# A change to a kernel

A Trainium2 kernel in raw Bass. Each change is traced through the code before it is run; then its result is given, and at the end why.

## The inputs

From the reference program:

~~~python
D_MODEL = 1024
BATCH = 1
SEQ = 1024
DEPTH = 1
DEC_BATCH = 8
DEC_SEQ = 8
PAST_LEN = 1024
PAGE_SIZE = 128
D_MIX = D_MODEL
H_DIFF = 4
QK_HEAD_DIM = D_MIX // 16
V_HEAD_DIM = 2 * QK_HEAD_DIM
DIFF_WIDTH = H_DIFF * V_HEAD_DIM
A_GROUPS = 4
A_WIDTH = D_MIX - DIFF_WIDTH
A_GROUP_DIM = A_WIDTH // A_GROUPS
CHUNK = 128
Q_COLS = H_DIFF * 2 * QK_HEAD_DIM
K_COLS = Q_COLS
V_COLS = DIFF_WIDTH
IN_COLS = Q_COLS + K_COLS + V_COLS + 2 * A_WIDTH
D_FF = 11 * D_MODEL // 4
CONV_W = 3
REL_BUCKETS = 32
REL_MAX_EXACT = REL_BUCKETS // 2
REL_MAX_DIST = 128
Q_BLOCK = 128
NORM_EPS = 1e-6
SUBLN_EPS = 1e-5
NEG_INF = -1e30
kernel_name = "hymba_diffattn_chunkmlp_convffn_step"
_drawn_inputs = setup_inputs
def setup_inputs(seed: int = 0) -> dict:
    key = jax.random.key(seed)
    ks = jax.random.split(key, 32)
    f = jnp.float32
    n_pages = PAST_LEN // PAGE_SIZE
    n_pool = (DEC_BATCH * n_pages * 5) // 4
    def nrm(k, shape, scale=1.0):
        return jax.random.normal(k, shape, f) * scale
    def gain(k, shape):
        return 1.0 + 0.05 * jax.random.normal(k, shape, f)
    page_table = jax.random.permutation(ks[5], n_pool)[:DEC_BATCH * n_pages]
    page_table = page_table.reshape(DEC_BATCH, n_pages).astype(jnp.int32)
    return {
        "x_prompt": nrm(ks[0], (BATCH, SEQ, D_MODEL)),
        "x_sample": nrm(ks[1], (DEC_BATCH, DEC_SEQ, D_MODEL)),
        "cache_k": nrm(ks[2], (DEPTH, n_pool, PAGE_SIZE, H_DIFF, 2 * QK_HEAD_DIM)),
        "cache_v": nrm(ks[3], (DEPTH, n_pool, PAGE_SIZE, H_DIFF, V_HEAD_DIM)),
        "state_conv": nrm(ks[4], (DEPTH, DEC_BATCH, CONV_W - 1, 2 * D_FF)),
        "page_table": page_table,
        "rel_bias": nrm(ks[6], (REL_BUCKETS, H_DIFF), 0.5),
        "norm_mix_pre": gain(ks[7], (DEPTH, D_MODEL)),
        "norm_mix_post": gain(ks[8], (DEPTH, D_MODEL)),
        "norm_ffn_pre": gain(ks[9], (DEPTH, D_MODEL)),
        "norm_ffn_post": gain(ks[10], (DEPTH, D_MODEL)),
        "w_in": nrm(ks[11], (DEPTH, D_MODEL, IN_COLS), D_MODEL ** -0.5),
        "lambda_q1": nrm(ks[12], (DEPTH, QK_HEAD_DIM), 0.1),
        "lambda_k1": nrm(ks[13], (DEPTH, QK_HEAD_DIM), 0.1),
        "lambda_q2": nrm(ks[14], (DEPTH, QK_HEAD_DIM), 0.1),
        "lambda_k2": nrm(ks[15], (DEPTH, QK_HEAD_DIM), 0.1),
        "subln_gain": gain(ks[16], (DEPTH, V_HEAD_DIM)),
        "sgu_ln_gain": gain(ks[17], (DEPTH, A_WIDTH)),
        "sgu_ln_bias": nrm(ks[18], (DEPTH, A_WIDTH), 0.02),
        "w_spatial": nrm(ks[19], (DEPTH, A_GROUPS, CHUNK, CHUNK), CHUNK ** -0.5),
        "b_spatial": 1.0 + nrm(ks[20], (DEPTH, A_GROUPS, CHUNK), 0.02),
        "w_out": nrm(ks[21], (DEPTH, D_MIX, D_MODEL), D_MIX ** -0.5),
        "w_up": nrm(ks[22], (DEPTH, D_MODEL, 2 * D_FF), D_MODEL ** -0.5),
        "conv_w": nrm(ks[23], (DEPTH, CONV_W, 2 * D_FF), CONV_W ** -0.5),
        "conv_b": nrm(ks[24], (DEPTH, 2 * D_FF), 0.02),
        "w_down": nrm(ks[25], (DEPTH, D_FF, D_MODEL), D_FF ** -0.5),
    }
def setup_inputs(seed=0):
    import zlib
    import numpy as np
    out = dict(_drawn_inputs(seed))
    spreads = {}
    factors = {'lambda_q2': 64.0,
     'sgu_ln_bias': 2.993,
     'b_spatial': 15.268,
     'conv_b': 3.468,
     'lambda_q1': 4.275,
     'subln_gain': 5.384}
    for name, (base, spread) in spreads.items():
        noise = np.random.default_rng([zlib.crc32(name.encode()), seed]).standard_normal(out[name].shape)
        drawn = base * np.exp(spread * noise) if base else spread * noise
        out[name] = __import__('jax').numpy.asarray(drawn.astype(out[name].dtype))
    for name, factor in factors.items():
        out[name] = (out[name] * factor).astype(out[name].dtype)
    return out
~~~

## The kernel

This version passes the check below. Parts that the changes do not touch are left out, as marked.

~~~python
import math
from contextlib import ExitStack
import numpy as np
import concourse.bass as bass
from concourse import mybir
ALU = mybir.AluOpType
ACT = mybir.ActivationFunctionType
AX = mybir.AxisListType
F32 = mybir.dt.float32
F32R = mybir.dt.float32r
I32 = mybir.dt.int32
P = 128
D = 1024
KD = D // P
SEQ = 1024
QB = SEQ // P
# ... lines 17 to 22 left out
H, DH, DV = 4, 64, 128
# ... lines 24 to 36 left out
def cols(s):
    return slice(NS + P * s, NS + P * (s + 1)) if s < STEPS - 1 else slice(0, NS)
def wide(s):
    return cols(s) if s < STEPS - 1 else slice(0, P)
# ... lines 41 to 46 left out
def bucket_lines():
    dist = 2 * P - 1 - np.arange(LINE)
    table = np.zeros((BUCKETS + 1, LINE), np.float32)
    for x, d in enumerate(dist):
# ... lines 51 to 72 left out
def _program(ctx, nc, x_prompt, x_sample, cache_k, cache_v, state_conv, page_table, rel_bias,
# ... lines 74 to 79 left out
    def at(name, offset, shape, dt=F32):
        return nc.alloc_sbuf_tensor_at(name, shape, dt, offset=BASE + offset)
# ... lines 82 to 84 left out
        def put(self, name, shape, dt=F32):
# ... lines 86 to 148 left out
    sq, sk = (at(n, 2 * ACT_BYTES + 1024 + 1024 * i, [P, H, NS]) for i, n in enumerate(("sq", "sk")))
# ... lines 150 to 157 left out
    k_tok = [at(f"k_tok{i}", a + 4096 * (i % 3), [P, 2, 512]) for i, a in enumerate(3 * [R0] + 3 * [R2 - STEPS * AW * 4])]
# ... lines 159 to 178 left out
    early = Region(R1, R2)
    rel_sb = early.put("rel_sb", [BUCKETS, H])
    rel_rep = early.put("rel_rep", [P, H, P])
    lines_sb = early.put("lines_sb", [P, LINE])
    line_out = early.put("line_out", [P, H, LINE])
    lam_in = early.put("lam_in", [P, 4, DH])
    lam_prod = early.put("lam_prod", [P, 2, DH])
# ... lines 186 to 217 left out
    wo_raw = [at(f"wo_raw{k}", a, [P, D]) for k, a in enumerate(wo_place)]
    wo_lo = [at(f"wo_lo{k}", a, [P, D], F32R) for k, a in enumerate(wo_place)]
# ... lines 220 to 263 left out
    PS = ctx.enter_context(nc.psum_tensor("PS", [P, 8, 512], F32))
# ... lines 265 to 316 left out
    score_ready = sem("score_ready")
    nmax_ready = sem("nmax_ready")
    prob_ready = sem("prob_ready")
    mix_ready = sem("mix_ready")
    turn_ready = sem("turn_ready")
# ... lines 322 to 337 left out
    CHUNKS = [slice(CW * c, CW * (c + 1)) for c in range(3)]
    KEPT = [slice(CW * c, min(CW * (c + 1), NTOK)) for c in range(3)]
# ... lines 340 to 342 left out
    for g, (kind, half) in enumerate(GROUPS):
# ... lines 344 to 370 left out
    for n, job in enumerate(jobs):
        first_of.setdefault(job[1], n)
    last_k_took = max(took[n][1] for n, job in enumerate(jobs) if job[0] == "k")
    last_gate = max(n for n, job in enumerate(jobs) if job[0] == "gate")
    n_u_done = max(took[n][1] for n, job in enumerate(jobs) if job[0] == "u")
    NSTEP = H * QB
# ... lines 377 to 385 left out
    def wide_step(i):
        return width(i) > 4
    def second_bank(i):
        return i in (1, 3, QB + 3, 2 * QB + 3)
    def banks_used(i):
        return {0, 1} if wide_step(i) else {1} if second_bank(i) else {0}
    def last_user(i, b):
        return max((j for j in range(i) if b in banks_used(j)), default=-1)
    def early(i):
        return last_user(i, 1 if second_bank(i) else 0) < i - 1
    JOINED = (QB, 2 * QB)
    PARTED = (4, QB + 4, 2 * QB + 4)
    def bank_user(i, b):
        return last_user(i - 1 if i - 1 in JOINED else i, b)
    def late_exponent(i):
        return i % 4 == 3 and i < 2 * QB + 4
    def wides_before(i):
        return sum(wide_step(j) for j in range(i))
    def score_from(i):
        return P if width(i) == 5 or i - 1 in JOINED else 512 if second_bank(i) else 0
# ... lines 406 to 508 left out
    def jobs_of(g):
        return [n for n, job in enumerate(jobs) if job[1] == g]
    PAIR_AT = [jobs_of(k + 1)[j * len(jobs_of(k + 1)) // len(pairs)] for k, pairs in enumerate(PAIR_SETS) for j in range(len(pairs))]
# ... lines 512 to 530 left out
    PIECES = [slice(4, 6), slice(0, 4), slice(6, KD)]
# ... lines 532 to 543 left out
    LAST_TILES = [STEPS - 1] + list(range(STEPS - 1))
# ... lines 545 to 551 left out
    LAST_PIECES = [(0, slice(0, 512)), (1, slice(512, 768)), (6, slice(768, D))]
# ... lines 553 to 591 left out
    def dve_split_w(dve, g, halves=(0, 1)):
        for p in [2 * g + a for a in halves]:
            ks = slice(4 * (p % 2), 4 * (p % 2) + 4)
# ... lines 595 to 598 left out
    def _(sp):
        for s in range(STEPS):
# ... lines 601 to 608 left out
            if s == 2:
                sp.dma_start(pages[:], page_table.rearrange("b n -> (b n)").rearrange("(a n) -> a n", a=1)).then_inc(setup_loaded, 16)
                for i, lam in enumerate((lambda_q1, lambda_q2, lambda_k1, lambda_k2)):
                    sp.dma_start(lam_in[:, i, :], lam[0:1, :].to_broadcast([P, DH])).then_inc(setup_loaded, 16)
# ... lines 613 to 617 left out
            if s == 5:
                sp.dma_start(ws_nat[:], w_spatial[0].rearrange("g t s -> t g s")).then_inc(gate_loaded, 16)
                sp.wait_ge(const_ready, 6)
                for b in range(NB):
                    o = slice(DS * b, DS * (b + 1))
# ... lines 623 to 683 left out
        v_jobs = [n for n, job in enumerate(jobs) if job[0] == "v"]
        for i, n in enumerate(v_jobs):
# ... lines 686 to 760 left out
        for j, q in enumerate(STATES_FIRST):
# ... lines 762 to 764 left out
        for j, q in enumerate(STATES_LAST):
# ... lines 766 to 775 left out
    def _(act):
# ... lines 777 to 836 left out
        for n, (kind, g, half, f, c) in enumerate(jobs):
# ... lines 838 to 844 left out
        last_q_took = max(took[n][1] for n, job in enumerate(jobs) if job[0] == "q")
# ... lines 846 to 851 left out
        def exponent(i, m):
# ... lines 853 to 859 left out
            nc.scalar.activation(dst, score_cols(i, m), ACT.Exp, scale=-1.0, bias=nmax[:, i % 4, m:m + 1],
                                 accum_out=prob_sum[:, i % 4, m:m + 1]).then_inc(prob_ready, 1)
        def take_turned(i):
            for t in range(turns(i)):
# ... lines 864 to 867 left out
                w = slice(512 * t, min(512 * (t + 1), P * width(i)))
                nc.scalar.copy(at_sb[:, i % 2, w], PS[:, ring_bank("turn", at_turn), 0:w.stop - w.start]).then_inc(at_taken, 1)
        def out_square(i):
            act.wait_ge(o_ready, i + 1)
            if i >= 1:
                act.wait_ge(osq_ready, i)
            nc.scalar.activation(PS[:, out_bank(i), DV:2 * DV], PS[:, out_bank(i), 0:DV], ACT.Square,
                                 scale=precip[:, i % 4, 0:1], accum_out=o_ssq[:, i % 4:i % 4 + 1]).then_inc(osq_ready, 1)
# ... lines 876 to 878 left out
            bank = ring_bank("out", g) if g < NSTEP // OB - 1 else 0
            nc.scalar.copy(res[:, g * OB // QB, c0:c0 + P * OB], PS[:, bank, :]).then_inc(ot_taken, 1)
        def own_exponent():
            act.wait_ge(omax_ready, 1)
            for pr in range(NB // 2):
                nc.scalar.activation(own[:, pr, :], own[:, pr, :], ACT.Exp, bias=part_nmax[:, pr, 2:3],
                                     accum_out=part_sum[:, pr, 2:3]).then_inc(oprob_ready, 1)
        def smp_exponent(pr, c):
            act.wait_ge(smax_ready, 2 * pr + c + 1)
            if pr == 1 or (pr >= 2 and c == 1):
                act.wait_ge(sat_ready, 2 * pr)
            elif pr == 3:
                act.wait_ge(sat_ready, 2 * pr - 2)
            nc.scalar.activation(s_prob[pr][c][:], PS[:, SMP_BANK, :], ACT.Exp, bias=part_nmax[:, pr, c:c + 1],
                                 accum_out=part_sum[:, pr, c:c + 1]).then_inc(sprob_ready, 1)
        def part_exponent(pr):
            act.wait_ge(snmax_ready, pr + 1)
            nc.scalar.activation(part_exp[:, pr, :], part_nmax[:, pr, :], ACT.Exp, scale=-1.0,
                                 bias=smp_nmax[:, pr:pr + 1]).then_inc(sexp_ready, 1)
        def smp_take(pr):
            act.wait_ge(sat_ready, 2 * pr + 1)
            if pr >= 1:
                act.wait_ge(pv_ready, 2 * pr)
            nc.scalar.copy(s_at[:], PS[:, AT_BANK, :].rearrange("p (n c) -> p n c", n=NPAGE)).then_inc(sat_taken, 1)
            act.wait_ge(sat_ready, 2 * pr + 2)
            nc.scalar.copy(s_own[:], PS[0:NS, PV_BANK, OWN_AT:OWN_AT + NS]).then_inc(sat_taken, 1)
        def split_ahead(t, piece=0):
            if t == 0 and piece == 0:
                act.wait_ge(gated_kept, AG)
                act.wait_ge(sscore_ready, 2 * (2 * NB - 2) + 2)
                act.wait_ge(turn_ready, turns_before(NSTEP - 3))
            if t == 0 and piece == 1:
                act.wait_ge(sscore_ready, 4 * NB)
                act.wait_ge(ot_taken, NSTEP // OB - 1)
            if t == 0 and piece == 2:
                act.wait_ge(turn_ready, turns_before(NSTEP - 2))
                act.wait_ge(sat_ready, 2 * (NB // 2 - 1))
            if t == 1:
                act.wait_ge(turn_ready, turns_before(NSTEP))
            if t == OB:
                act.wait_ge(ot_taken, NSTEP // OB)
            if t == STEPS - 1:
                act.wait_ge(sout_ready, 2)
            s, ks = TILES[t], PIECES[piece] if t == 0 else slice(0, KD)
            nc.scalar.copy(act_lo[:, ks, cols(s)], res[:, ks, cols(s)]).then_inc(ahead_ready, 1)
        def split_place(t, piece=0):
            s, ks = TILES[t], PIECES[piece] if t == 0 else slice(0, KD)
            act.wait_ge(rest_ready, ready_split(t, piece))
            nc.scalar.copy(act_hi[:, ks, cols(s)], res[:, ks, cols(s)]).then_inc(act_ready, 1)
        def split_w_out(k):
            act.wait_ge(wo_loaded[k // 6], 16 * (6 if k < 6 else 2))
            if k == WO_SPLIT[0]:
                act.wait_ge(rows_stored, 16 * STEPS)
            if k < 4:
                act.wait_ge(o_ready, NSTEP - 2 * k)
            elif k < 6:
                act.wait_ge(sscore_ready, 2)
            else:
                act.wait_ge(mix_ready, NSTEP)
                act.wait_ge(o_ready, NSTEP - 1)
            nc.scalar.copy(wo_hi[:, k, :], wo_raw[k][:]).then_inc(wo_hi_ready, 1)
        act.wait_ge(job_ready, len(jobs))
# ... lines 941 to 948 stand in the diff
                take_turned(i - 2)
            if i >= 1 and late_exponent(i - 1) and i % 8 == 0:
                smp_exponent((i - 1) // 8, 1)
                part_exponent((i - 1) // 8)
            if i == NSTEP - 3:
                split_w_out(4)
            if i == NSTEP - 2:
                split_w_out(2)
            if i == NSTEP - 1:
                split_place(0, 0)
            if i % OB == 3 and i >= 7:
# ... lines 960 to 965 stand in the diff
            if i == 1:
                own_exponent()
            if i in SMP_STEP:
                smp_take(SMP_STEP.index(i))
            if i % 4 == 3 and i < NSTEP - 1 and not late_exponent(i):
                smp_exponent(i // 8, i // 4 % 2)
                if i % 8 == 7:
                    part_exponent(i // 8)
            if i == NSTEP - 4:
                split_w_out(3)
                split_w_out(5)
            if i == NSTEP - 2:
                split_ahead(0, 0)
        split_ahead(0, 2)
        take_turned(NSTEP - 2)
        split_place(0, 1)
        split_w_out(1)
        out_square(NSTEP - 3)
        smp_exponent(NB // 2 - 1, 1)
        part_exponent(NB // 2 - 1)
        split_w_out(6)
        split_place(0, 2)
        take_turned(NSTEP - 1)
        split_w_out(7)
        out_square(NSTEP - 2)
        out_square(NSTEP - 1)
        split_w_out(0)
        split_ahead(1)
        split_place(1)
        smp_take(NB // 2 - 1)
        take_out(NSTEP // OB - 1)
        split_ahead(2)
        def x2_hi(t):
            for h in range(2):
                act.wait_ge(xt_ready, 2 * STEPS + 2 * t + h + 1)
                src = PS[:, turn_bank(t, h), :].rearrange("p (k t) -> p k t", k=4)[:, :, 0:rows(t)]
                nc.scalar.copy(act_hi[:, 4 * h:4 * h + 4, cols(TILES[t])], src).then_inc(xt_hi_ready, 1)
        def wu_hi_first(half):
            act.wait_ge(wo_used, 1)
            act.wait_ge(w_loaded[half], UP_BASE + 16)
            nc.scalar.copy(wu_hi[:, half], wu_raw[:, half]).then_inc(wu_hi_ready, 1)
        for t in range(STEPS):
            r, j = rows(t), Y_BANK[t % 2]
            if t + 2 < STEPS:
                split_place(t + 2)
            if t + 3 < STEPS:
                split_ahead(t + 3)
            act.wait_ge(y_ready, t + 1)
            if t == 0:
                act.wait_ge(pv_ready, NB)
            if t >= 1:
                act.wait_ge(ssq_ready, STEPS + t)
            y = PS[0:r, j:j + 2, :].rearrange("p a b -> p (a b)")
            if t == STEPS - 1:
                act.wait_ge(xmid_ready, t - 1)
                nc.scalar.copy(y_nrm[NS:P, 0, :], PS[NS:P, j:j + 2, :].rearrange("p a b -> p (a b)")).then_inc(ycopy_ready, 1)
                x2_hi(t - 2)
                act.wait_ge(half_added, 1)
                y = y_nrm[0:r, 0, :]
            nc.scalar.activation(junk2[0:r, :], y, ACT.Square, accum_out=ssq2[0:r, t:t + 1]).then_inc(yssq_ready, 1)
            if t == STEPS - 2:
                wu_hi_first(0)
# ... lines 1028 to 1101 left out
        for j, q in enumerate(STATES_FIRST):
# ... lines 1103 to 1111 left out
        for t, pos in enumerate(NORM_POS[:STEPS - 1]):
# ... lines 1113 to 1123 left out
        for p, (bank, cs) in enumerate(LAST_PIECES):
# ... lines 1125 to 1127 left out
        for j, q in enumerate(STATES_LAST):
# ... lines 1129 to 1133 left out
        for p, (bank, cs) in enumerate(LAST_PIECES):
# ... lines 1135 to 1138 left out
    def _(pool):
# ... lines 1140 to 1160 left out
        for i, w in enumerate((wsT, wbT)):
# ... lines 1162 to 1184 left out
        for i in range(NSTEP):
            c = slice(i % 4, i % 4 + 1)
# ... lines 1187 to 1195 left out
        def root2(src, mean, dst, t, src_sem, n, done_sem):
            r, c = rows(t), slice(t, t + 1)
# ... lines 1198 to 1201 left out
        for t in range(STEPS):
            root2(ssq2, mean_sq2, rstd2, t, yssq_ready, t + 1, yrstd_ready)
            root2(ssq3, mean_sq3, rstd3, t, ssq_ready, STEPS + t + 1, rstd_ready)
            if t == 0:
                for g in range(2):
                    pool.wait_ge(smean_ready, g + 1)
                    c = slice(4 * g, 4 * g + 4)
# ... lines 1209 to 1237 left out
        for t, pos in enumerate(NORM_POS[:STEPS - 1]):
# ... lines 1239 to 1241 left out
            r, c = rows(s), slice(s, s + 1)
# ... lines 1243 to 1247 left out
        c = slice(STEPS - 2, STEPS - 1)
# ... lines 1249 to 1255 left out
    def _(dve):
# ... lines 1257 to 1281 left out
        for s in range(STEPS):
# ... lines 1283 to 1289 left out
            cs = slice(512 if s == 0 else 0, D)
# ... lines 1291 to 1328 left out
        def far_max(i, m):
            dve.wait_ge(first_ready, 2 * wides_before(i) + m + 1)
            nc.vector.tensor_reduce(far_min[:, i % 4, m:m + 1], score_cols(i, m)[:, 0:edge(i)], AX.X, ALU.min).then_inc(far_ready, 1)
        def near_max(i, m):
            h, w = i // QB, P * width(i)
            dve.wait_ge(score_ready, 2 * (i + 1 if i in JOINED else i) + m + 1)
            if wide_step(i):
                dve.wait_ge(far_ready, 2 * wides_before(i) + m + 1)
            c = edge(i) if wide_step(i) else 0
            near = score_cols(i, m)[:, c:w]
            nc.vector.tensor_tensor_reduce(near, near, bias_sb[:, h, 4 * P - (w - c):4 * P], 1.0,
                                           far_min[:, i % 4, m:m + 1] if wide_step(i) else -NEG, ALU.add, ALU.min,
                                           accum_out=nmax[:, i % 4, m:m + 1]).then_inc(nmax_ready, 1)
        def mix(i):
            w = P * width(i)
            dve.wait_ge(prob_ready, 2 * i + 2)
# ... lines 1345 to 1353 left out
        def out_norm(i):
            dve.wait_ge(ofac_ready, i + 1)
            if i >= QB:
                dve.wait_ge(ot_ready, (i - QB) // OB + 1)
            nc.vector.scalar_tensor_tensor(o_nrm[:, i % QB, :], PS[:, out_bank(i), 0:DV], o_fac[:, i % 4:i % 4 + 1], sub_gain[:],
                                           ALU.mult, ALU.mult).then_inc(onrm_ready, 1)
        def place_queries():
            dve.wait_ge(qp_zero, 1)
            dve.wait_ge(sqk_ready, 2)
            for b2 in range(2):
                for m in range(2):
                    d = slice(DH * m, DH * m + DH)
# ... lines 1366 to 1389 left out
        def smp_factors(pr):
            c = slice(pr, pr + 1)
# ... lines 1392 to 1409 left out
        def norm_rows(g):
# ... lines 1411 to 1414 left out
            c = slice(4 * g, 4 * g + 4)
# ... lines 1416 to 1428 left out
        def split_rest(t, piece=0):
            s, ks = TILES[t], PIECES[piece] if t == 0 else slice(0, KD)
# ... lines 1431 to 1436 left out
        def ahead():
            dve.wait_ge(lam_exp_ready, 1)
            nc.vector.tensor_scalar(lam_dif, lam_exp[:, 1:2], LAM_INIT, None, ALU.subtract).then_inc(lam_step, 1)
            dve.wait_ge(lam_step, 4)
            nc.vector.tensor_tensor(neg_lam, lam_dif, lam_exp[:, 0:1], ALU.subtract).then_inc(lam_ready, 1)
            place_queries()
            dve.wait_ge(sel_loaded, 32)
            dve.wait_ge(lam_ready, 1)
            nc.vector.scalar_tensor_tensor(row_coef, select_sb[:, 65:66], neg_lam, select_sb[:, 64:65],
                                           ALU.mult, ALU.add).then_inc(rowcoef_step, 1)
            nc.vector.tensor_scalar(gain_col, gain_col, 1.0 - LAM_INIT, None, ALU.mult).then_inc(rowcoef_step, 1)
            dve.wait_ge(bias_loaded, 16)
            dve.wait_ge(bias_zero, 1)
            for i in range(2):
                for m in range(2):
                    near_max(i, m)
        for n, (kind, g, half, f, c) in enumerate(jobs):
            if g > split - 1 and g + 1 < len(GROUPS) and g + 1 > split:
                split = g + 1
                dve_split_w(dve, split)
            if n == len(jobs) - 1:
                ahead()
            if n in PAIR_AT:
                turn_pair(PAIR_AT.index(n))
            if n in NORM_AT:
                s = NORM_AT.index(n)
                if s < STEPS:
                    layer_stats(s)
                if s >= 1:
                    center(s - 1)
            if kind in ON_ACT:
                continue
            dve.wait_ge(job_ready, n + 1)
            if kind in ("q", "k"):
                w = KEPT[c].stop - KEPT[c].start
                dst = (qT if kind == "q" else kT)[:, 2 * half + f, KEPT[c]]
                if kind == "q":
                    nc.vector.tensor_scalar(dst, PS[:, bank_of[n], 0:w], -DH ** -0.5, None, ALU.mult).then_inc(dve_took, 1)
                else:
                    nc.vector.tensor_copy(dst, PS[:, bank_of[n], 0:w]).then_inc(dve_took, 1)
            elif kind == "gate":
                s, w = c, rows(c)
                b_of = bs[:] if s < STEPS - 1 else bs_smp[:].rearrange("p g b t -> p g (b t)")
                if s == 0:
                    dve.wait_ge(act_took, n_u_done)
                    dve.wait_ge(gate_loaded, 16 * (4 + NB))
                    dve.wait_ge(bs_ready, NB)
                if s >= 2:
                    dve.wait_ge(gate_mul, s - 1)
                ps = PS[:, bank_of[n], :].rearrange("p (g t) -> p g t", g=AG)[:, :, 0:w]
                nc.vector.tensor_tensor(g_sum[:, s % 2, :, 0:w], ps, b_of, ALU.add).then_inc(dve_took, 1)
                dve.wait_ge(dve_took, took[n][1])
                nc.vector.tensor_tensor(uT[:, :, cols(s)], g_sum[:, s % 2, :, 0:w], uT[:, :, cols(s)],
                                        ALU.mult).then_inc(gate_mul, 1)
            else:
                r = rows(c)
                vh = slice(GC * half, GC * half + GC)
                if c == 0 and half == 0:
                    dve.wait_ge(job_ready, last_gate + 1)
                    dve.wait_ge(sgu_stored, 16)
                nc.vector.tensor_copy(v_all[0:r, c, vh], PS[0:r, bank_of[n], 0:GC]).then_inc(dve_took, 1)
                if c == STEPS - 1:
                    dve.wait_ge(dve_took, took[n][1])
                    if half == 0:
# ... lines 1501 to 1514 stand in the diff
                own_max()
            if i in ZERO_STEP and i >= 28:
                zero_values()
            if i == NSTEP - 3:
# ... lines 1519 to 1533 stand in the diff
                smp_softmax(i // 8, i // 4 % 2)
            if i % 8 == 0 and i >= 8:
                smp_factors(i // 8 - 1)
            if i in ZERO_STEP and i < 28:
                zero_values()
            if i - 1 in SMP_STEP:
                take_rows(SMP_STEP.index(i - 1))
            if i == NSTEP - 2:
                split_rest(0, 0)
                split_w_out(2)
        smp_softmax(NB // 2 - 1, 1)
        split_rest(0, 1)
        split_rest(0, 2)
        mix(NSTEP - 1)
        zero_values()
        split_w_out(1)
        smp_factors(NB // 2 - 1)
        split_w_out(6)
        out_norm(NSTEP - 3)
        split_w_out(7)
        out_norm(NSTEP - 2)
        split_w_out(0)
        split_rest(1)
        out_norm(NSTEP - 1)
        take_rows(NB // 2 - 1)
        split_rest(2)
        dve.wait_ge(gain_loaded, 48)
        def x2_lo(t):
            for h in range(2):
                dve.wait_ge(xt_hi_ready, 2 * STEPS + 2 * t + h + 1)
                src = PS[:, turn_bank(t, h), :].rearrange("p (k t) -> p k t", k=4)[:, :, 0:rows(t)]
                dst = cols(TILES[t])
                nc.vector.tensor_tensor(act_lo[:, 4 * h:4 * h + 4, dst], src, act_hi[:, 4 * h:4 * h + 4, dst].bitcast(F32),
                                        ALU.subtract).then_inc(xt_lo_ready, 1)
        def wu_lo_first(half):
            dve.wait_ge(wo_used, 2)
            dve.wait_ge(wu_hi_ready, half + 1)
            nc.vector.tensor_tensor(wu_lo[:, half], wu_raw[:, half], wu_hi[:, half].bitcast(F32), ALU.subtract).then_inc(wu_lo_ready, 1)
        for t in range(STEPS):
            r, j = rows(t), Y_BANK[t % 2]
            if t + 3 < STEPS:
                split_rest(t + 3)
            y = PS[0:r, j:j + 2, :].rearrange("p a b -> p (a b)")
            if t == STEPS - 2:
                dve.wait_ge(y_ready, t + 1)
                nc.vector.tensor_copy(act_hi[:, :, NS:P], act_lo[:, :, 0:NS].bitcast(F32)).then_inc(act_ready, 1)
            if t == STEPS - 1:
                wu_lo_first(1)
                x2_lo(t - 2)
                dve.wait_ge(xres_loaded[1], 16 * (STEPS // 2 + 1))
                nc.vector.tensor_tensor(y_nrm[0:r, 0, :], y, x_res[0:r, 1, :], ALU.add).then_inc(half_added, 1)
                y = y_nrm[0:r, 0, :]
                x2_lo(t - 1)
                dve.wait_ge(half_added, 1)
            dve.wait_ge(yrstd_ready, t + 1)
            nc.vector.scalar_tensor_tensor(y_nrm[0:r, t % 2, :], y, rstd2[0:r, t:t + 1], gain_post[0:r, :], ALU.mult, ALU.mult).then_inc(ynrm_ready, 1)
            dve.wait_ge(ynrm_ready, t + 1)
            dve.wait_ge(xres_loaded[t % 2], 16 * (t // 2 + 1))
            if t >= 2:
                dve.wait_ge(xmid_stored[t % 2], 16 * (t // 2))
                dve.wait_ge(nrm_ready, STEPS + t - 1)
# ... lines 1595 to 1683 left out
        for bank in (6, 7):
# ... lines 1685 to 1761 left out
        def final_norm(t, cs=slice(0, D)):
# ... lines 1763 to 1791 left out
        both = slice(LAST_PIECES[1][1].start, D)
# ... lines 1793 to 1798 left out
        for bank, cs in LAST_PIECES:
# ... lines 1800 to 1802 left out
    def _(pe):
# ... lines 1804 to 1809 left out
        def project(n):
# ... lines 1811 to 1821 left out
                for h in range(H):
                    mm = nc.tensor.transpose(PS[0:rows(c), bank_of[n], P * h:P * h + P], kT[:, h, cols(c)], ident[:])
            elif kind == "gate":
                if c == 0:
                    pe.wait_ge(ws_cut, 2)
                pe.wait_ge(vn_ready, c + 1)
                r, w = rows(c), wsT if c < STEPS - 1 else wbT
                for a in range(AG):
                    mm = nc.tensor.matmul(PS[:, bank_of[n], P * a:P * a + r], va[0:r, c, P * a:P * a + P], w[:, a, :],
                                          start=True, stop=True)
            else:
                if kind in ("va", "v"):
                    out, stat, mov = PS[:, bank_of[n], 0:GC], wide(c), slice(0, GC)
                    pairs = [(a[:, k, stat], w[:, g % 2, k, :]) for k in range(KD)
                             for a, w in ((act_hi, w_hi), (act_hi, w_lo), (act_lo, w_hi))]
                else:
                    out = PS[:, bank_of[n], 0:kept(c)]
                    pairs = [(w[:, g % 2, k, P * f:P * f + P], a[:, k, KEPT[c]]) for k in range(KD)
                             for w, a in ((w_hi, act_hi), (w_hi, act_lo), (w_lo, act_hi))]
                for i, (lhs, rhs) in enumerate(pairs):
                    if n == 0 and i == len(pairs) // 2:
                        pe.wait_ge(w_lo_ready, 2)
                        pe.wait_ge(xt_lo_ready, 2)
                    mm = nc.tensor.matmul(out, lhs, rhs, start=(i == 0), stop=(i == len(pairs) - 1))
            mm.then_inc(job_ready, 1)
        pe.wait_ge(pad_zero, 2)
        bias_lines((0, 1))
        for s in range(STEPS):
            for h in range(2):
                j = 2 * s + h
                if s == 0 and h == 0:
                    pe.wait_ge(half_ready, 1)
                else:
                    pe.wait_ge(nrm_ready, s + 1)
                if j >= 4:
                    pe.wait_ge(xt_lo_ready, j - 3)
                for k in range(4):
                    mm = nc.tensor.transpose(PS[:, j % 4, P * k:P * k + rows(s)],
                                             x_nrm[0:rows(s), s % 2, P * (4 * h + k):P * (4 * h + k + 1)],
                                             ident[0:rows(s), 0:rows(s)])
                mm.then_inc(xt_ready, 1)
            if s == 0:
                bias_lines((2,))
                pe.wait_ge(xt_lo_ready, 1)
                project(0)
                bias_lines((3,))
            if s >= 2:
                pe.wait_ge(xt_lo_ready, 2 * s)
                project(s - 1)
        pe.wait_ge(gate_loaded, 16 * (4 + NB))
        pe.wait_ge(xt_lo_ready, 2 * STEPS - 2)
        for i, (w, n) in enumerate(((ws_nat, P), (ws_bd, NS))):
            for g in range(AG):
                mm = nc.tensor.transpose(PS[0:n, 2 + i, n * g:n * g + n], w[:, g, :], ident[0:n, 0:n])
            mm.then_inc(ws_turned, 1)
        pe.wait_ge(xt_lo_ready, 2 * STEPS)
        project(STEPS - 1)
        def scores(i, only=None):
            h, n = i // QB, width(i)
            w = P * n
            if i in (QB + 3, 2 * QB + 3):
                pe.wait_ge(sat_taken, 2 * (i // QB))
# ... lines 1884 to 1897 stand in the diff
            if n == STEPS + 1:
                pe.wait_ge(ws_taken, 2)
            if n == len(jobs) - 1:
                for b in range(4):
                    pe.wait_ge(*bank_last[b])
                scores(0)
                scores(1)
            project(n)
        def ring_free(kind, n):
            at_fill = ring.index((kind, n))
            return ring_taken[at_fill - 2] if at_fill >= 2 else bank_last[4 + at_fill]
        def turn(i):
            n = width(i)
            pe.wait_ge(mix_ready, i + 1)
            for t in range(turns(i)):
                at_turn = turns_before(i) + t
                if ("turn", at_turn) not in LAST_TURNS:
                    pe.wait_ge(*ring_free("turn", at_turn))
                for k in range(4 * t, min(4 * t + 4, n)):
                    mm = nc.tensor.transpose(PS[:, ring_bank("turn", at_turn), P * (k % 4):P * (k % 4) + P],
                                             prob0[:, i % 2, P * k:P * k + P], ident[:])
                mm.then_inc(turn_ready, 1)
        def weigh(i):
            h, n = i // QB, width(i)
            pe.wait_ge(at_taken, turns_before(i + 1))
            if i == 0:
                pe.wait_ge(own_biased, NB // 2)
            if 1 <= i < NSTEP - 2:
                pe.wait_ge(onrm_ready, i)
            for k in range(n):
                mm = nc.tensor.matmul(PS[:, out_bank(i), 0:DV], at_sb[:, i % 2, P * k:P * k + P], v_all[:, k, DV * h:DV * h + DV],
                                      start=(k == 0), stop=(k == n - 1))
            mm.then_inc(o_ready, 1)
        def turn_out(g):
            pe.wait_ge(onrm_ready, OB * (g + 1))
            if g < NSTEP // OB - 1:
                pe.wait_ge(*ring_free("out", g))
                bank = ring_bank("out", g)
            else:
                bank = 0
            first = min(width(OB * g), width(OB * g + OB - 1))
            for i in range(OB * g, OB * g + OB):
                c0 = P * (width(i) - first)
                mm = nc.tensor.transpose(PS[:, bank, c0:c0 + P], o_nrm[:, i % QB, :], ident[:])
            mm.then_inc(ot_ready, 1)
        def own_scores():
            pe.wait_ge(qp_ready, 4)
            for pr in range(NB // 2):
                for b2 in range(2):
                    for h in range(H):
                        mm = nc.tensor.matmul(PS[32 * h:32 * h + 32, OWN_BANK, NS * pr:NS * pr + NS], qp[:, 2 * pr + b2, h, :], sk[:, h, :],
                                              start=(b2 == 0), stop=(b2 == 1))
            mm.then_inc(oscore_ready, 1)
        def smp_scores(j):
            u = j // 2
            pr, c, b2 = unit(u)
            ks = slice(2 * P * (j % 2), 2 * P * (j % 2) + 2 * P)
            pe.wait_ge(kt_loaded[kt_place(u)], kt_count(u))
            if b2 == 0 and u >= 2:
                pe.wait_ge(sprob_ready, u // 2)
            for h in range(H):
                out = PS[32 * h:32 * h + 32, SMP_BANK, ks].rearrange("r (p i t) -> r i p t", p=2, t=32)
                mm = nc.tensor.matmul(out, qp[:, 2 * pr + b2, h, :], kt[u][:, j % 2, :, :, h, :],
                                      start=(j % 4 == 0), stop=(j % 4 == 3))
            mm.then_inc(sscore_ready, 1)
        def smp_turn(pr):
            pe.wait_ge(cmat_ready, 3 * pr + 3)
            for p in range(NPAGE):
                mm = nc.tensor.matmul(PS[:, AT_BANK, NS * p:NS * p + NS], s_prob[pr][p // 4][:, P * (p % 4):P * (p % 4) + P], c_mat[:, p // 4, :],
                                      start=True, stop=True)
            mm.then_inc(sat_ready, 1)
            pe.wait_ge(pv_zero, pr + 1)
            nc.tensor.matmul(PS[0:NS, PV_BANK, OWN_AT:OWN_AT + NS], own[:, pr, :], c_mat[:, 2, :], start=True, stop=True).then_inc(sat_ready, 1)
        def smp_weigh(b):
            pr, b2 = b // 2, b % 2
            cols_b = slice(DV * b2, DV * b2 + DV)
            pe.wait_ge(sat_taken, 2 * pr + 2)
            pe.wait_ge(vp_loaded[b % 2], 16 * NPAGE * (b // 2 + 1))
            for p in range(NPAGE):
                for h in range(H):
                    q = slice(32 * b2 + DS * h, 32 * b2 + DS * h + DS)
                    nc.tensor.matmul(PS[32 * h:32 * h + DS, PV_BANK, cols_b], s_at[:, p, q], vpage[b % 2][:, p, DV * h:DV * h + DV],
                                     start=(p == 0), stop=False)
            for h in range(H):
                q = slice(32 * b2 + DS * h, 32 * b2 + DS * h + DS)
# ... lines 1983 to 1989 stand in the diff
                scores(i)
            if i in JOINED:
                scores(i + 1)
            if i % OB == 3 and i >= 7:
                turn_out((i - 7) // OB)
            if i in SMP_STEP:
                smp_turn(SMP_STEP.index(i))
            if i - 1 in SMP_STEP:
                smp_weigh(2 * SMP_STEP.index(i - 1) + 1)
            if i == 0:
                pe.wait_ge(v_kept, 2)
                pe.wait_ge(*bank_last[OWN_BANK])
                own_scores()
# ... lines 2003 to 2009 stand in the diff
                    weigh(i - 2)
                if i + 1 in PARTED:
                    scores(i + 1, 0)
                if i >= 1:
                    turn(i - 1)
            if i in SMP_STEP:
                smp_weigh(2 * SMP_STEP.index(i))
        def turn_rows(g):
            pe.wait_ge(oscaled_ready, g + 1)
            for b in range(4):
                mm = nc.tensor.transpose(PS[:, 1 + g, P * b:P * b + P], o_rows[g][:, DV * b:DV * b + DV], ident[:])
            mm.then_inc(oturn_ready, 1)
        def turn_x2(t):
            pe.wait_ge(nrm_ready, STEPS + t + 1)
            if t == 0:
                pe.wait_ge(ot_taken, NSTEP // OB)
            if t == 1:
                pe.wait_ge(sout_ready, 2)
            if t == STEPS - 2:
                pe.wait_ge(half_added, 1)
            for h in range(2):
                j = 2 * t + h
                if j >= 4:
                    pe.wait_ge(xt_lo_ready, 2 * STEPS + j - 3)
                for k in range(4):
                    mm = nc.tensor.transpose(PS[:, turn_bank(t, h), P * k:P * k + rows(t)],
                                             x2_nrm[0:rows(t), t % 2, P * (4 * h + k):P * (4 * h + k + 1)],
                                             ident[0:rows(t), 0:rows(t)])
                mm.then_inc(xt_ready, 1)
        def out_products(t, k, first, last):
            parts = ((act_hi, wo_hi[:, k]), (act_hi, wo_lo[k]), (act_lo, wo_hi[:, k]))[:3 if t < STEPS - 1 else 2]
            for half in range(2):
                for j, (a, w) in enumerate(parts):
                    mm = nc.tensor.matmul(PS[:, Y_BANK[t % 2] + half, :], a[:, k, wide(TILES[t])], w[:, 512 * half:512 * half + 512],
                                          start=(first and j == 0), stop=(last and j == len(parts) - 1))
            return mm
        for t in range(STEPS):
            if t >= 1:
                pe.wait_ge(act_ready, ready_split(t) + (t == STEPS - 1))
            if t >= 2:
                pe.wait_ge(ynrm_ready, t - 1)
            for j, k in enumerate(FIRST_K if t == 0 else range(KD)):
                if t == 0 and j == KD - 1:
                    pe.wait_ge(onrm_ready, NSTEP - 1)
                    smp_turn(NB // 2 - 1)
                if t == 0:
                    pe.wait_ge(wo_lo_ready, WO_SPLIT.index(k) + 1)
                    pe.wait_ge(act_ready, ready_split(0, PIECE_OF[k]))
                if t == 0 and j == 0:
                    pe.wait_ge(ot_taken, NSTEP // OB - 1)
                    pe.wait_ge(at_taken, turns_before(NSTEP - 2))
                if t == 0 and j == 1:
                    turn(NSTEP - 2)
                    weigh(NSTEP - 3)
                if t == 0 and j == 2:
                    turn(NSTEP - 1)
                if t == 0 and j == 3:
                    weigh(NSTEP - 2)
                if t == 0 and j == KD - 2:
                    weigh(NSTEP - 1)
                mm = out_products(t, k, j == 0, j == KD - 1)
                if t == STEPS - 1 and k in (1, 3):
# ... lines 2072 to 2093 left out
        def up_chunk(half, c):
            parts = [(a, b, k) for k in range(KD) for a, b in ((wu_hi, act_hi), (wu_hi, act_lo), (wu_lo, act_hi))]
            for j, (a, b, k) in enumerate(parts):
                mm = nc.tensor.matmul(PS[:, 3 * half + c, 0:kept(c)], a[:, half, k, :], b[:, k, KEPT[c]],
                                      start=(j == 0), stop=(j == len(parts) - 1))
# ... lines 2099 to 2111 left out
        def ffn_pe(i, first, last):
            for t in range(4):
# ... lines 2114 to 2123 left out
                if last and t == 3:
                    pe.wait_ge(cs_kept, 4 * (NIT - 1))
                    pe.wait_ge(ybank_free, SHARES + 2)
                    for j, q in enumerate(STATES_FIRST):
# ... lines 2128 to 2137 left out
        def down_parts(s):
            if s == STEPS - 1:
                return [(g_hi[:, e, 0:2 * NS], w, e) for e in range(2) for w in (wd_hi, wd_lo)]
            t = slice(2 * NS + P * s, 2 * NS + P * s + P)
            return [(g, w, e) for e in range(2)
                    for g, w in ((g_hi[:, e, t], wd_hi), (g_hi[:, e, t], wd_lo), (g_lo[:, e, P * s:P * s + P], wd_hi))]
        def down_share(i):
# ... lines 2145 to 2147 left out
            for n in range(YJ):
                t, half = n // 2, n % 2
                pe.wait_ge(ybank_free, YJ * i + n + 1)
                parts = down_parts(t)
                for j, (g, w, e) in enumerate(parts):
                    mm = nc.tensor.matmul(PS[:, 6 + half, :], g, w[:, e, 512 * half:512 * half + 512],
                                          start=(j == 0), stop=(j == len(parts) - 1))
                mm.then_inc(down_ready, 1)
        iterations(pe, ffn_pe)
        def last_parts(s, e):
            if s == STEPS - 1:
                return [(g2_hi[e][:, 0:2 * NS], w[e]) for w in (wd2_hi, wd2_lo)]
            t = slice(2 * NS + P * s, 2 * NS + P * s + P)
            return [(g2_hi[e][:, t], wd2_hi[e]), (g2_hi[e][:, t], wd2_lo[e]), (g2_lo[e][:, P * s:P * s + P], wd2_hi[e])]
        def share_before(t, half):
            for j, (g, w, e) in enumerate(down_parts(LAST_TILES[t])):
                nc.tensor.matmul(PS[:, LAST_BANK[t % 4] + half, :], g, w[:, e, 512 * half:512 * half + 512], start=(j == 0), stop=False)
        def share_last(t, half):
            for e in range(2):
# ... lines 2167 to 2174 left out
                parts = last_parts(LAST_TILES[t], e)
                for j, (g, w) in enumerate(parts):
                    mm = nc.tensor.matmul(PS[:, LAST_BANK[t % 4] + half, :], g, w[:, 512 * half:512 * half + 512],
                                          start=False, stop=(e == 1 and j == len(parts) - 1))
# ... lines 2179 to 2203 left out
        for bank, cs in LAST_PIECES:
            pe.wait_ge(ybank_free, SHARES + 2 + PIECE_FREE[bank])
            whole = [(g, w[:, e], e) for g, w, e in down_parts(STEPS - 2)] + [(g, w, e) for e in range(2) for g, w in last_parts(STEPS - 2, e)]
            for j, (g, w, e) in enumerate(whole):
# ... lines 2208 to 2211 left out
        for j, q in enumerate(STATES_LAST):
# ... lines 2213 to 2220 left out
_OUTS = [(1, SEQ, D), (NB, DS, D), (1, 1, SEQ, H, 2 * DH), (1, 1, SEQ, H, DV), (1, 1, 2, 2 * FF),
         (1, NB, DS, H, 2 * DH), (1, NB, DS, H, DV), (1, NB, 2, 2 * FF), (1, NB, DS, AW)]
def kernel(**inputs):
# ... lines 2224 to 2235 left out
    for i, shape in enumerate(_OUTS):
# ... lines 2237 to 2240 left out
~~~

## The check

Each version is built for the chip and then run in the instruction-level simulator with its race detector on. The run must end, and the outputs must be finite and agree with the reference within bounds. A version can fail by a data race, a semaphore race, a deadlock, NaN or inf, wrong values, a read of memory that it has not written, or a refusal by the build. The simulator fills memory that was never written with NaN and refuses most reads of bytes that still belong to an earlier tile.

## Change 1, to the kernel above

~~~diff
--- before.py
+++ after.py
@@ -941,8 +941,6 @@
         exponent(0, 0)
         exponent(0, 1)
         for i in range(NSTEP):
-            if i >= 3:
-                out_square(i - 3)
             if i >= 1 and late_exponent(i - 1) and i % 8 == 4:
                 smp_exponent((i - 1) // 8, 0)
             if i >= 2:
@@ -960,6 +958,8 @@
                 take_out((i - 7) // OB)
             if i >= 1:
                 exponent(i, 0)
+                if 2 <= i < NSTEP - 1:
+                    out_square(i - 2)
                 if i == NSTEP - 1:
                     split_ahead(0, 1)
                 exponent(i, 1)
@@ -1501,14 +1501,18 @@
                         dve.wait_ge(ktok_stored[1], 16 * NPAIR // 2)
                     nc.vector.tensor_copy(v_smp[0:NS, vh], v_all[0:NS, c, vh]).then_inc(v_kept, 1)
         for i in range(NSTEP):
-            if i >= 2 and early(i):
+            if i >= 2:
                 if wide_step(i):
                     far_max(i, 0)
-                    far_max(i, 1)
+                    if early(i):
+                        far_max(i, 1)
+                    if i >= 3:
+                        out_norm(i - 3)
+                    near_max(i, 0)
                 else:
                     near_max(i, 0)
-            if i == 3:
-                out_norm(i - 3)
+                    if i >= 3:
+                        out_norm(i - 3)
             if i >= 1:
                 mix(i - 1)
             if i == 1:
@@ -1519,15 +1523,10 @@
                 split_w_out(3)
                 split_w_out(5)
                 split_w_out(4)
-            for m in range(2):
+            if i >= 2:
                 if wide_step(i) and not early(i):
-                    far_max(i, m)
-                if i >= 3 and m == 0 and wide_step(i) and not i == 3:
-                    out_norm(i - 3)
-                if i >= 2 and (wide_step(i) or not early(i) or m == 1):
-                    near_max(i, m)
-                if i >= 3 and m == 0 and not wide_step(i) and not i == 3:
-                    out_norm(i - 3)
+                    far_max(i, 1)
+                near_max(i, 1)
             if i == 0:
                 own_softmax()
             if i % 4 == 3 and i < NSTEP - 1:
@@ -1884,14 +1883,14 @@
                 pe.wait_ge(orows_ready, i // QB)
             qs = slice(NS + P * (n - 1), NS + P * n)
             parts = [(0, edge(i)), (edge(i), w)] if wide_step(i) else [(0, w)]
-            for j, (c, e) in enumerate(parts):
-                if only is not None and j != only:
-                    continue
-                user = bank_user(i, 1 if second_bank(i) else j)
-                if user >= 0:
-                    pe.wait_ge(prob_ready, 2 * user + 2)
-                for m in range(2):
-                    d = slice(DH * m, DH * m + DH)
+            for m in range(2):
+                d = slice(DH * m, DH * m + DH)
+                for j, (c, e) in enumerate(parts):
+                    if only is not None and j != only:
+                        continue
+                    user = bank_user(i, 1 if second_bank(i) else j)
+                    if user >= 0:
+                        pe.wait_ge(prob_ready, 2 * user + m + 1)
                     mm = nc.tensor.matmul(score_cols(i, m)[:, c:e], qT[d, h, qs], kT[d, h, NS + c:NS + e], start=True, stop=True)
                     mm.then_inc(score_ready if e == w else first_ready, 1)
         for n in range(STEPS, len(jobs)):
@@ -1983,7 +1982,11 @@
                 mm = nc.tensor.matmul(PS[32 * h:32 * h + DS, PV_BANK, cols_b], s_own[:, q], v_smp[0:NS, DV * h:DV * h + DV],
                                       start=False, stop=True)
             mm.then_inc(pv_ready, 1)
+        def samples_first(i):
+            return i >= 2 and i % 4 != 0
         for i in range(NSTEP):
+            if samples_first(i):
+                smp_scores(i)
             if i in PARTED:
                 scores(i, 1)
             elif i >= 2 and i - 1 not in JOINED:
@@ -2003,7 +2006,7 @@
                 pe.wait_ge(*bank_last[SMP_BANK])
             if i == 1:
                 smp_scores(0)
-            if i >= 1:
+            if i >= 1 and not samples_first(i):
                 smp_scores(i)
             if i < NSTEP - 1:
                 if i >= 2:
~~~

### Trace

1. The hunks in order.
- ACT: `out_square(i - 3)` at the top of a step becomes `out_square(i - 2)` between `exponent(i, 0)` and `exponent(i, 1)`. It touches `o_ready`, `osq_ready`, `o_ssq` and `out_bank`.
- DVE, before `mix(i - 1)`: `near_max(i, 0)` and `out_norm(i - 3)` now run there for every i >= 2, and so does `far_max(i, 0)` on wide steps. It touches score banks, `nmax` and `far_min`.
- DVE, after `mix(i - 1)`: only `far_max(i, 1)` when not early, and `near_max(i, 1)`.
- PE `scores`: m becomes the outer loop, and the wait becomes `prob_ready >= 2 * user + m + 1`.
- PE: `samples_first(i)` moves `smp_scores(i)` ahead of `scores(i)` when i >= 2 and i % 4 != 0. It touches `SMP_BANK`, `sscore_ready`, `sprob_ready` and `kt`.

2. Does the ACT hunk keep every `out_square` exactly once? NSTEP is 32. The loop guard `2 <= i < NSTEP - 1` gives i = 2..30, hence squares 0..28. The tail adds 29, 30 and 31. The old loop gave i = 3..31, also 0..28. The count closes.

3. Can `out_square(i - 2)` hang inside ACT step i?
- It waits `o_ready >= i - 1`, that is `weigh(i - 2)`, which PE issues in step i.
- Weigh waits `at_taken >= turns_before(i - 1)`, given by `take_turned(i - 2)`, which stands earlier in ACT step i. It also waits `onrm_ready >= i - 2`, from `out_norm(i - 3)`, in DVE step i after `near_max(i, 0)`.
- That norm needs square i - 3, issued in ACT step i - 1.
- First trip, i = 2: `weigh(0)` needs `take_turned(0)` and `own_biased`. Middle trip, i = 11: `out_norm(8)` waits `ot_ready >= 1`, and `turn_out(0)` is at PE step 7. Last trip, i = 30: `weigh(28)` is in PE step 30.
- No cycle appears in the printed lines. The square's slot `o_ssq[:, i % 4]` is also safe: `weigh(i - 2)` waited for norm i - 3.

4. Do the sample products stall when issued first? In `smp_scores(j)` the wait on `sprob_ready` is `u // 2` for b2 == 0. For j = 5 that is 1, already met at j = 4, which keeps its late place. For j = 3, 7 and so on, the move makes `smp_softmax`'s input earlier. `smp_scores(1)` still runs once at i = 1, since `samples_first(1)` is false. This closes.

5. `sscore_ready` reaching 32 used to imply that `scores(31)` had completed; it no longer does. Does `split_ahead(0, 1)` then overwrite `qT` or `kT` under the m = 1 score product? It writes `act_lo`. The projections read `act_lo` as a moving operand while finished q and k jobs are already being kept in `qT` and `kT`, so those cannot share bytes with it. This use closes. The SP waits on the same semaphore stand in left-out lines.

6. Does the finer wait in `scores` free the right bank? For an ordinary step i = 6, both banks' user is 5. The m = 0 products wait `prob_ready >= 11`, which is `exponent(5, 0)`; the m = 1 products wait 12. `score_cols` itself is left out, but `banks_used` counts two banks per m, so each map has its own. `score_ready` still rises m = 0 then m = 1, and `first_ready` does the same. The thresholds `2 * i + m + 1` and `2 * wides_before(i) + m + 1` keep their meaning.

7. `near_max(i, 0)` now precedes `mix(i - 1)`. The mix holds `dve.wait_ge(prob_ready, 2 * i + 2)` for its own index, so the moved access lost a wait on both exponents of step i - 1. For an ordinary step, is that wait supplied elsewhere? `near_max(6, 0)` waits `score_ready >= 13`, and that product itself waited for `exponent(5, 0)`. So the order holds through PE.

8. Does the same chain hold for a joined pair? `JOINED = (QB, 2 * QB)` is (8, 16).
- At PE step 8: `scores(8)` then `scores(9)`. For i = 9, `bank_user` uses `last_user(8, b)`, because i - 1 is joined. The user is therefore 7 (or earlier), never 8.
- `score_from(9)` returns P, beside step 8's columns starting at 0. `second_bank(9)` is false and step 9 is narrow, so `banks_used(8)` and `banks_used(9)` are both {0}. The two steps share bank 0 of each map at different columns. The `2 * (i + 1 if i in JOINED else i) + m + 1` term in `near_max` confirms it: step 8's reader waits until PE has also written step 9.
- `near_max(8, 0)` waits `score_ready >= 19`, and `near_max(8, 1)` waits 20. `near_max(9, 0)` waits 19, already met, and has no other wait since step 9 is not wide.

9. What separates `exponent(8, 0)`, where ACT reads that bank, from `near_max(9, 0)`, where DVE reads and writes it?
- Old code: `early(9)` is `last_user(9, 0) < 8`, that is 8 < 8, false. So `near_max(9, 0)` stood after `mix(8)`, whose wait `prob_ready >= 18` covered both exponents.
- New code: DVE step 8 has, in this order, `near_max(8, 0)`, `out_norm(5)`, `mix(7)`, `near_max(8, 1)`, `smp_factors(0)`; the left-out `ZERO_STEP` and `SMP_STEP` decide whether `zero_values` or `take_rows` also stands there. Step 9 opens with `near_max(9, 0)`. `mix(7)` waits `prob_ready >= 16`, short of the 17 that `exponent(8, 0)` gives. `out_norm(5)` depends on `out_square(5)`, issued in ACT step 7. The sample factors come from `part_exponent(0)`, which ACT issues before `exponent(8, 0)`; the body of `smp_factors` is left out.
- `exponent(8, 0)` starts only after `near_max(8, 0)`, and nothing printed makes DVE wait for its end.

10. Are disjoint columns enough? The Trainium skill's PSUM page says that ScalarE and VectorE on one bank and quadrant at once raise a collision even at disjoint columns, so ordering must go by bank. Both accesses span all partitions. The pair is therefore an unordered bank conflict, and i = 16 with 17 repeats it. For m = 1, `near_max(9, 1)` still follows `mix(8)` and is ordered.

11. Weighing: counts, the moved square, the sample products and the per-map waits all close on printed lines. The one break is the joined pair, where the old mix supplied the only order between `exponent(8, 0)` and `near_max(9, 0)`. The missing edge exists on every schedule, while values would probably stay correct because the columns differ. The forecast is a report of a PSUM bank race around step 9, before any output check.

Verdict before the run: it fails with a data race (chance of passing: 7 in 100).

### Result

The version failed with a data race.

~~~text
PsumBankConflict: PSUM bank conflict (core 0): DVE READ(PS) and the earlier Activation READ(PS) both use PSUM bank 0, partitions 0-31, and nothing orders them: the earlier instruction is Activation instruction #177 and engine DVE is only synchronized with Activation instructions through #176.
Prior Instruction I-2830 : ACT Activation wait:S[turn_ready]>=10 out=[dt.float32@prob0_104_set:[[2048, 128], [1, 128]], dt.float32@small_57_set+120:[[256, 128], [1, 1]]] in=[dt.float32@PS_set:[[4096, 128], [1, 128]], dt.float32@small_57_set+112:[[256, 128], [1, 1]], -1, 0] func=ActivationFunctionType.Exp  update:S[prob_ready]++1
Current Instruction I-4817 : DVE TENSOR_TENSOR_REDUCE_ADD_MIN wait:S[score_ready]>=19 out=[dt.float32@PS_set+128:[[4096, 128], [1, 256]], dt.float32@small_57_set+114:[[256, 128], [1, 1]]] in=[dt.float32@PS_set+128:[[4096, 128], [1, 256]], dt.float32@bias_sb_108_set+768:[[2048, 128], [1, 256]], 1000000000000000000000000000000, 1] isa_opcode=174 verify=True op_name=TENSOR_TENSOR_REDUCE_ADD_MIN rd1_en=True subdim=0 shape=CustomDveShape.TTSS imm2=0.0 row=1 perf_max=0 stateful=False 
~~~

## Trying a fix

Steps 8 to 10 found this fault. The DVE instruction, waiting `score_ready` >= 19 and starting at column 128, fits `near_max(9, 0)`; Activation #177, the one DVE is not synchronized past, fits `exponent(8, 0)`, on 128 columns of bank 0. A repair can supply `prob_ready` >= 17 there, and 33 for step 17.

~~~diff
--- before.py
+++ after.py
@@ -1333,4 +1333,6 @@
             h, w = i // QB, P * width(i)
             dve.wait_ge(score_ready, 2 * (i + 1 if i in JOINED else i) + m + 1)
+            if i - 1 in JOINED:
+                dve.wait_ge(prob_ready, 2 * (i - 1) + m + 1)
             if wide_step(i):
                 dve.wait_ge(far_ready, 2 * wides_before(i) + m + 1)
~~~

The new wait orders `near_max` of steps 9 and 17 after the same map's exponent of steps 8 and 16, and leaves the moved order alone. It should not deadlock: the old step 9 opened with `mix(8)`, which waited for the larger count 18, and `near_max(8, 0)` already stands in DVE step 8. No count or space changes. The remaining risk is a hidden second fault, chiefly in left-out users of `sscore_ready`, whose products now run ahead of `scores`. Chance of passing: 77 in 100.

The patched version passed the check.

The run shows that the simulator accepts every order in the patched version, which was not run on a chip. The patch cures the fault: `near_max(9, 0)` and `near_max(17, 0)` now wait for the exponent that shares their bank. For m = 1 the wait adds nothing, since `mix(8)` and `mix(16)` already hold it. Given up is only DVE's start of those two calls before that exponent ends.

## Why change 1 failed

The rule, from the Trainium skill's PSUM page, is that two engines need an order per bank and quadrant, even at disjoint columns and for two reads. In the passing kernel `early(9)` is false, which put `near_max(9, 0)` behind `mix(8)` and its wait for 18. By that page a chip is harmed if the accesses overlap: error 1004 and mostly wrong data read. That was not run.

The trace in hindsight. Steps 8 to 10 decided it, and their counts 19, 16 and 17 hold.

Step 1 is false in "`out_norm(i - 3)` now run there for every i >= 2": the guard is `if i >= 3`. Step 3 is false for wide steps in placing `out_norm(i - 3)` "after `near_max(i, 0)`": there the norm stands before it, after `far_max`, and the argument of step 3 does not depend on this. Step 11 is false for a chip in "values would probably stay correct because the columns differ": the PSUM page reports wrong data for colliding readers at disjoint columns too.

Step 5 left SP waits unseen, step 6 inferred the banks of `score_cols`, and step 9 rested on the left-out body of `smp_factors` and on the left-out `ZERO_STEP` and `SMP_STEP`, which decide whether `zero_values` or `take_rows` also stands in DVE step 8; the message confirms step 9's conclusion by "only synchronized with Activation instructions through #176". The patched version's pass settles the doubts of steps 3 to 6 for the simulator only. The failing run stopped at its first conflict, so it did not show the repeat at steps 16 and 17.

To carry over. When a PSUM access moves ahead of a call that held a wait, check it against every access by another engine to the same bank and quadrant, at any columns, read or write, for an order. Look especially where one producer fills a bank for two steps at once, since its wait then gives no order between the engines that use those two steps.
